# A change to a kernel

A Trainium2 kernel in raw Bass. Each change is traced through the code before it is run; then its result is given, and at the end why.

## The inputs

From the reference program:

~~~python
D_MODEL = 2048
BATCH = 1
SEQ = 512
DEPTH = 1
PLE_DIM = 256
ATT_HEADS = 16
ATT_HD = 64
ATT_W = ATT_HEADS * ATT_HD
ROT_DIM = ATT_HD // 4
ROPE_THETA = 500000.0
DILATION_CFG = ((128, 1), (512, 4), (2048, 16))
HG_HEADS = 8
HG_DK = 128
HG_DV = 128
HG_W = HG_HEADS * HG_DV
HG_F = HG_HEADS * HG_DK
HG_CHUNK = 64
MIX_W = ATT_W + HG_W
SPLITS = (ATT_W, ATT_W, ATT_W, ATT_W,
          HG_F, HG_F, HG_F, HG_W, HG_W)
IN_W = sum(SPLITS)
SPLIT_IDX = [int(i) for i in np.cumsum(SPLITS)[:-1]]
EPS = 1e-6
NEG = -1e30
DEPTH_2 = 2
HEAD_DIM = 128
RET_HEADS = 6
RET_W = RET_HEADS * HEAD_DIM
RET_CHUNK = 128
DIFF_HEADS = 4
DIFF_QK = HEAD_DIM // 2
DIFF_W = DIFF_HEADS * HEAD_DIM
Q_BLOCK = 128
LRU_W = 768
LRU_BLOCKS = 8
LRU_BW = LRU_W // LRU_BLOCKS
CONV_W = 4
LRU_C = 8.0
D_MIX = RET_W + DIFF_W + LRU_W
SPLIT_SIZES = (RET_W, RET_W, RET_W, RET_W,
               DIFF_W, DIFF_W, DIFF_W, DIFF_W,
               LRU_W, LRU_W)
D_IN = sum(SPLIT_SIZES)
def setup_inputs(seed=0):
    out = dict(first_inputs(seed))
    for name, value in second_inputs(seed + 1).items():
        if name != "x":
            out[name + "_2"] = value
    return out
def setup_inputs(seed=0):
    import zlib
    import numpy as np
    out = dict(_drawn_inputs(seed))
    spreads = {}
    factors = {'lb_fwd': 8.0,
     'lb_bwd': 8.0,
     'diff_lambda_k1_2': 2.853,
     'diff_subln_g_2': 3.597,
     'lru_ba_2': 64.0,
     'lru_bx_2': 63.673,
     'lru_conv_b_2': 3.939}
    for name, (base, spread) in spreads.items():
        noise = np.random.default_rng([zlib.crc32(name.encode()), seed]).standard_normal(out[name].shape)
        drawn = base * np.exp(spread * noise) if base else spread * noise
        out[name] = __import__('jax').numpy.asarray(drawn.astype(out[name].dtype))
    for name, factor in factors.items():
        out[name] = (out[name] * factor).astype(out[name].dtype)
    return out
~~~

## The kernel

This version passes the check below. Parts that the changes do not touch are left out, as marked.

~~~python
from contextlib import ExitStack
import numpy as np
import concourse.bass as bass
from concourse import mybir
F32 = mybir.dt.float32
F32R = mybir.dt.float32r
U8 = mybir.dt.uint8
I32 = mybir.dt.int32
ACT = mybir.ActivationFunctionType
ALU = mybir.AluOpType
AX = mybir.AxisListType
P = 128
S = 512
D = 2048
KT = D // P
# ... lines 16 to 19 left out
X_ROW = 14
PRIMED = 1
# ... lines 22 to 28 left out
PAIRS = 8
LAYERS = 2
RET_HEADS, DIF_HEADS, LRU_TILES = 6, 4, 6
LRU_BW = 96
T_PP, T_HGG, T_HG, T_ATT, T_OUT, T_PG, T_L2 = 0, 2, 10, 42, 74, 90, 106
R_LX, R_RET, R_DIF, R_LG, R_OUT, PER_LAYER = 0, 6, 30, 46, 52, 68
# ... lines 35 to 54 left out
class Tile:
    def __init__(self, c, *terms):
        self.c, self.terms = c, terms
    def plus(self, n):
        return Tile(self.c + n, *self.terms)
    def times(self, k, add=0):
        v = self.c * k + add
        for m, i in self.terms:
            v = i * (m * k) + v
        return v
    def pair(self):
        v = self.c // 2
        for m, i in self.terms:
            v = i * (m // 2) + v
        return v
    @property
    def odd(self):
        return self.c % 2
def build(nc, wt, xT, pT, pos1, pos2, par1, par2, dlam, gw, cst, idn, masks, bias, dec, cmask, out):
    ctx = ExitStack()
    with ctx:
        sems = {}
        def sb(name, shape, dt=F32):
            return ctx.enter_context(nc.sbuf_tensor(name, shape, dt))
        def sem(name):
            if name not in sems:
                sems[name] = ctx.enter_context(nc.semaphore(name))
            return sems[name]
# ... lines 83 to 87 left out
        UH = sb("u_high", [P, KT, S], F32R)
        UL = sb("u_low", [P, KT, S], F32R)
        MIX = sb("mixed", [P, KT, S])
        W = sb("work", [P, ROWS, S])
        work_at = nc.sbuf_base - ROWS * S * 4
        XW = nc.alloc_sbuf_tensor_at("next_weights", [P, 16, S], F32R, offset=work_at + E_ROW * S * 4)
        XV = nc.alloc_sbuf_tensor_at("out_weights", [P, 8, S], F32R, offset=work_at + X_ROW * S * 4)
# ... lines 95 to 102 left out
        SM = sb("small", [P, 64])
        PRIME = sb("prime", [1, len(REUSE_SIGNALS) + 1])
        Z = [ctx.enter_context(nc.psum_tensor(f"z{i}", [P, S], F32)) for i in range(2)]
        SC = [ctx.enter_context(nc.psum_tensor(f"scores{i}", [P, S], F32)) for i in range(2)]
        TP = [ctx.enter_context(nc.psum_tensor(f"turned{i}", [P, S], F32)) for i in range(2)]
        OB = ctx.enter_context(nc.psum_tensor("o_bank", [P, S], F32))
        def row(r, n=1):
            return W[:, r, :] if n == 1 else W[:, r:r + n, :]
        def view(r, off, dims):
            a = W[:]
            return bass.AP(a.tensor, r * S + off, [a.ap[0]] + dims)
        H = 0
        E = E_ROW
        SQ0, SQ1, ACC, RSTD = 32, 33, 34, 35
# ... lines 117 to 124 left out
        RA = [0, S, 2 * S - P, 3 * S - 3 * P]
        LTB, LR, LI, LA = 3, 5, 6, 7
        GW, XC = 9, 16
        SPARE = {2: SC[0], 3: SC[1]}
        PG_BANK = {2: SC[0], 3: SC[1]}
        LX_BANK = {2: SC[0], 3: SC[1], 4: TP[0], 5: TP[1]}
        XHI, XLO = (0, 8), (4, 12)
        def four(r, buf=None):
# ... lines 133 to 138 stand in the diff
        def _(sp):
            def load(t):
                sp.dma_start(RAW[:, t.odd, :], wt[t.times(1)]).then_inc(sem("w_raw1" if t.odd else "w_raw0"), 16)
            load(Tile(0))
            load(Tile(1))
            with sp.Fori(1, NT // 2) as g:
                for o in range(2):
                    t = Tile(o, (2, g))
                    sp.wait_ge(sem("l_ready"), t.times(4, -4))
# ... lines 148 to 151 left out
        def _(pool):
# ... lines 153 to 155 left out
            def low_parts(t):
                for q in range(4):
                    pool.wait_ge(sem("h_ready"), t.times(4, q + 1))
# ... lines 159 to 161 left out
            def low_parts_apart(t, x, buf=None):
                for q in range(4):
                    pool.wait_ge(sem("h_ready"), t.times(4, q + 1))
# ... lines 165 to 167 left out
            def add_residual(tiles):
                pool.wait_ge(sem("x0_loaded"), 16)
                pool.wait_ge(sem("h_loaded"), LAYERS * 64 + 64)
# ... lines 171 to 198 left out
        def _(pe):
            def quarter(t, q, gen=None, spare=None, behind=2):
                bank = Z[t.odd] if spare is None else spare
                if q == 0 and spare is None:
                    if t.c in (T_HGG, T_HGG + 1) and not t.terms:
                        pe.wait_ge(sem("e_out"), 16)
                    else:
                        pe.wait_ge(sem("z_free"), t.times(1, 1 - T_HGG - behind))
                pe.wait_ge(sem("l_ready"), t.times(4, q + 1))
                for k in range(4 * q, 4 * q + 4):
                    if gen is not None:
                        pe.wait_ge(sem("u_ready"), gen * 16 + k + 1)
                    for n, (w, u) in enumerate(((WH, UH), (WH, UL), (WL, UH))):
                        mm = pe.matmul(bank[:], w[:, k, :], u[:, k, :], start=(k == 0 and n == 0),
                                       stop=(k == KT - 1 and n == 2))
                mm.then_inc(sem("w_free"), 1)
            def three_tiles(t, gen):
                pe.wait_ge(sem("z_free"), t.times(1, -T_HGG))
                for q in range(4):
                    pe.wait_ge(sem("l_ready"), t.times(4, 8 + q + 1))
                    for k in range(4 * q, 4 * q + 4):
# ... lines 220 to 223 left out
                        for x, bank in enumerate((Z[0], Z[1], SC[0])):
                            for n, (w, u) in enumerate(((hi, UH), (hi, UL), (lo, UH))):
                                mm = pe.matmul(bank[:], w[x], u[:, k, :], start=(k == 0 and n == 0),
                                               stop=(k == KT - 1 and n == 2))
                    mm.then_inc(sem("w_free"), 3)
            def pair_step(t, k, gen):
                q = k // 4
                if k == 0:
                    pe.wait_ge(sem("z_free"), t.times(1, -T_HGG))
                if k % 4 == 0:
                    pe.wait_ge(sem("l_ready"), t.times(4, 4 + q + 1))
                pe.wait_ge(sem("u_ready"), gen * 16 + k + 1)
                c = slice((k - 4 * q) * P, (k - 4 * q + 1) * P)
                hi = [XV[:, XHI[0] + q, c], WH[:, k, :]]
                lo = [XV[:, XLO[0] + q, c], WL[:, k, :]]
                for x in range(2):
                    for n, (w, u) in enumerate(((hi, UH), (hi, UL), (lo, UH))):
                        mm = pe.matmul(Z[x][:], w[x], u[:, k, :], start=(k == 0 and n == 0),
                                       stop=(k == KT - 1 and n == 2))
                if k % 4 == 3:
                    mm.then_inc(sem("w_free"), 2)
# ... lines 245 to 250 stand in the diff
            def sum_rows_last(n):
                pe.wait_ge(sem("sq_used"), PRIMED + n + 15)
                pe.matmul(OB[:], ONES[:], row(ACC), start=True, stop=False)
                pe.wait_ge(sem("sq_ready"), n + 16)
                pe.matmul(OB[:], ONES[:], row(SQ1), start=False, stop=True).then_inc(sem("sq_used"), 1)
            def turn_v(src, wait, done):
                pe.wait_ge(*wait)
# ... lines 258 to 260 left out
            def hg_work(j, p):
                def level(n):
# ... lines 263 to 269 left out
                    if n <= 8:
                        bank = SC[n % 2]
# ... lines 272 to 287 left out
                    else:
                        pe.wait_ge(sem("hvn_ready"), j + 1)
                        pe.wait_ge(sem("hro_ready"), PRIMED + j)
                        for c in range(4):
                            bank = TP[c // 2]
# ... lines 293 to 296 left out
                if p == 1:
                    turn_v(row(VT), (sem("z_free"), j * 4 + (T_HG + 4 - T_HGG)), "hv_turned")
# ... lines 299 to 308 left out
            def att_work(j, p):
                if p == 0:
                    pe.wait_ge(sem("pte0"), PRIMED + j * 4)
                    turn_v(row(VTA), (sem("qt_ready"), j + 1), "v_turned")
# ... lines 313 to 330 left out
                if p in ATT_VALUES:
                    a = ATT_VALUES[p]
                    if a == 0:
                        pe.wait_ge(sem("att_done"), PRIMED + j)
# ... lines 335 to 403 left out
            def step(t, work=None, j=None, between={}, behind=(2, 2, 2, 2), **kw):
                for p in range(16):
                    s, q = divmod(p, 4)
                    if t is not None:
                        quarter(t.plus(s), q, behind=behind[s])
                    if work is not None:
                        WORK[work](j, p, **kw)
                    if p in between:
                        between[p]()
            pe.wait_ge(sem("p_split"), 2)
            for m in range(KT):
# ... lines 415 to 419 left out
                for k in range(2):
                    for i, (w, u) in enumerate(((WH, PH), (WH, PL), (WL, PH))):
                        mm = pe.matmul(Z[m % 2][:], w[:, 2 * n + k, :], u[:, k, :], start=(k == 0 and i == 0),
                                       stop=(k == 1 and i == 2))
                mm.then_inc(sem("w_free") if n % 2 else sem("e_even"), 1)
            for m in range(8):
                for q in range(4):
                    quarter(Tile(T_HGG + m), q, 0 if m == 0 else None, SPARE.get(m), 4 if m in (4, 5) else 2)
# ... lines 428 to 430 left out
                    sum_rows(row(ACC), OB, (sem("sq_used"), PRIMED + 16), "ss_done")
            step(Tile(T_HG))
            with pe.Fori(1, HG_HEADS) as i:
                step(Tile(T_HG, (4, i)), work="hg", j=i - 1)
            step(Tile(T_ATT), work="hg", j=HG_HEADS - 1)
            pe.wait_ge(sem("hg_done"), PRIMED + HG_HEADS)
            with pe.Fori(1, PAIRS) as i:
# ... lines 438 to 444 stand in the diff
            sum_rows_last(16)
            three_tiles(Tile(T_PG), 2)
            for m in range(3, 6):
                for q in range(4):
                    quarter(Tile(T_PG + m), q, None, PG_BANK.get(m), 4)
            with pe.Fori(3, KT // 2) as i:
                for s in range(2):
                    for q in range(4):
                        quarter(Tile(T_PG + s, (2, i)), q)
            sum_rows_last(32)
            for l in range(LAYERS):
                three_tiles(Tile(T_L2 + l * PER_LAYER), l * 2 + 3)
                for m in range(3, LRU_TILES):
                    for q in range(4):
                        quarter(Tile(T_L2 + R_LX + m, (PER_LAYER, l)), q, None, LX_BANK[m])
                        if m == 4 and q == 1:
                            sum_rows(row(ACC), OB, (sem("sq_used"), PRIMED + l * 32 + 64), "ss_done")
                step(Tile(T_L2 + R_RET, (PER_LAYER, l)), behind=(6, 6, 2, 2))
                for h in range(1, RET_HEADS + 1):
# ... lines 464 to 466 left out
                    step(Tile(T_L2 + R_RET + 4 * h, (PER_LAYER, l)), work="ret",
                         j=l * RET_HEADS + h - 1, b=h - 1)
                pe.wait_ge(sem("gate_read"), PRIMED + l * 12 + 12)
                pe.wait_ge(sem("ret_done"), l * RET_HEADS + (RET_HEADS + PRIMED))
                with pe.Fori(1, DIF_HEADS) as i:
                    step(Tile(T_L2 + R_DIF, (PER_LAYER, l), (4, i)),
                         work="dif", j=l * DIF_HEADS + i - 1)
                step(Tile(T_L2 + R_LG, (PER_LAYER, l)), work="dif", j=l * DIF_HEADS + DIF_HEADS - 1)
                for m in range(4, LRU_TILES):
# ... lines 476 to 482 stand in the diff
                sum_rows_last(l * 32 + 64)
        @block.scalar
        def _(act):
            def high(t, q, taken=None):
                n = t.plus(1)
                act.wait_ge(sem("w_raw1" if n.odd else "w_raw0"), n.pair() * 16 + 16)
                act.wait_ge(sem("w_free"), t.times(4, q + 1) if taken is None else taken)
                act.activation(WH[:, 4 * q:4 * q + 4, :],
                               RAW[:, n.odd, 512 * q:512 * q + 512].rearrange("p (k c) -> p k c", k=4),
                               ACT.Copy).then_inc(sem("h_ready"), 1)
            def high_apart(t, q, x, buf=None):
                act.wait_ge(sem("w_raw1" if t.odd else "w_raw0"), t.pair() * 16 + 16)
                act.activation(four(XHI[x] + q, buf),
                               RAW[:, t.odd, 512 * q:512 * q + 512].rearrange("p (k c) -> p k c", k=4),
                               ACT.Copy).then_inc(sem("h_ready"), 1)
            def copy(dst, src, done=None, **kw):
                i = act.activation(dst, src, ACT.Copy, **kw)
                if done:
                    i.then_inc(sem(done), 1)
            def inv_root(bank, dst, width, wait, done, out=None):
                act.wait_ge(*wait)
                act.activation(dst, bank[:], ACT.Ln, bias=CS[:, C_EPS:C_EPS + 1], scale=1.0 / width)
                act.drain()
                act.activation(dst if out is None else out, dst, ACT.Exp, scale=-0.5).then_inc(sem(done), 1)
            def gate_exp(t, src=RW, dst=TM, done="gexp"):
                act.wait_ge(sem("z_free"), t.times(1, -T_HGG + 1))
                act.activation(row(dst), row(src), ACT.Exp, scale=-1.0).then_inc(sem(done), 1)
            def gate_sigmoid(n):
# ... lines 511 to 515 left out
                act.activation(row(TM), row(TM), ACT.Exp, scale=-1.0).then_inc(sem("gexp"), 1)
            def hg_work(j, p):
# ... lines 518 to 538 left out
                if p == 13:
                    act.wait_ge(sem("hav_done"), PRIMED + j + 1)
                    act.activation(row(HSQ), OB[:], ACT.Square).then_inc(sem("hsq_ready"), 1)
# ... lines 542 to 562 left out
            def ret_work(j, p, load=None, b=None, cl=None):
                if p == 9:
                    if cl is not None:
                        act.wait_ge(sem("cl_ready"), cl)
                    for g in range(2):
                        act.wait_ge(sem("gate_done"), j * 2 + g + 1)
                        act.wait_ge(sem("scan_done"), PRIMED + j)
                        act.activation(row(LR + g), SC[g][:], ACT.Exp, bias=SM[:, 32 + 6 * g + b:33 + 6 * g + b],
                                       scale=-1.0).then_inc(sem("gate_read"), 1)
                if p == 10:
                    act.wait_ge(sem("r_ready"), j + 1)
                    act.activation(row(LA), row(LR), ACT.Exp, scale=SM[:, 44 + b:45 + b]).then_inc(sem("a_ready"), 1)
                    act.activation(MIX[:, 10 + b, :], row(LR), ACT.Exp, scale=SM[:, 50 + b:51 + b]).then_inc(sem("a_ready"), 1)
                if p == 13:
# ... lines 577 to 579 left out
                    act.activation(MIX[:, 10 + b, :], MIX[:, 10 + b, :], ACT.Exp, scale=0.5).then_inc(sem("mult_ready"), 1)
# ... lines 581 to 587 left out
                if p == 6:
                    act.wait_ge(sem("ret_done"), PRIMED + j)
                    act.wait_ge(sem("rav_done"), PRIMED + j + 1)
                    act.activation(row(NRO), OB[:], ACT.Square).then_inc(sem("rsq_ready"), 1)
                if p == 8:
                    inv_root(TP[1], row(NRO), P, (sem("rss_done"), j + 1), "rro_ready")
            def dif_work(j, p):
                if p == 0:
                    act.wait_ge(sem("dav_done"), PRIMED + j * 4)
                    act.wait_ge(sem("dv_turned"), j + 1)
                    copy(row(VN), TP[0][:], "dvn_ready")
                if p in DIF_SOFTMAX:
                    a = DIF_SOFTMAX[p]
                    w = (a + 1) * P
                    for hd in range(2):
# ... lines 603 to 605 left out
                        act.activation(row(PRB + hd)[:, 0:w], row(SMR + hd)[:, 0:w], ACT.Exp, bias=SM[:, hd:hd + 1],
                                       scale=-1.0, accum_out=SM[:, 2 + hd:3 + hd]).then_inc(sem("dexp_done"), 1)
                if p in DIF_TURN:
# ... lines 609 to 612 left out
                    copy(row(PT)[:, 0:w], TP[0][:, 0:w], "dpte")
                if p == 15:
                    act.wait_ge(sem("dif_done"), PRIMED + j)
                    act.wait_ge(sem("dav_done"), PRIMED + j * 4 + 4)
                    act.activation(row(NRO), OB[:], ACT.Square).then_inc(sem("dsq_ready"), 1)
                    inv_root(TP[1], row(NRO), P, (sem("dss_done"), j + 1), "dro_ready")
            WORK = {"hg": hg_work, "att": att_work, "ret": ret_work, "dif": dif_work}
            def step(t, gate=None, gates=None, hg=False, work=None, j=None, apart=False, between={}, **kw):
# ... lines 621 to 627 stand in the diff
                        between[p]()
                    if hg and p in (3, 7, 11):
                        gate_exp(t.plus(s), SG, SE, "sg_exp")
                    if work is not None:
                        WORK[work](j, p, **kw)
                    if gate is not None and p == 15:
                        gate_sigmoid(gate)
                    if gates is not None and q == 3:
                        gate_sigmoid(gates + s)
            def operand(t, src, scale=None, new=None, late=None, weights=True, done=None, taken=None):
                act.wait_ge(sem("w_free"), t.times(4))
                for q, (a, b) in enumerate(((0, 8), (8, 12), (12, 14), (14, 16))):
                    if late is not None and a == 14:
                        act.wait_ge(*late)
                    with act.Fori(a, b) as m:
                        if new is not None:
                            act.wait_ge(sem("h_new"), m + 1 + new)
                        if scale is None:
                            act.activation(UH[:, m, :], src[:, m, :], ACT.Copy).then_inc(sem("uh_ready"), 1)
                        else:
                            act.activation(UH[:, m, :], src[:, m, :], ACT.Copy,
                                           scale=scale[:, bass.ds(m, 1)]).then_inc(sem("uh_ready"), 1)
                    if weights:
                        high(t, q)
                    if done is not None:
                        done(q, a, b)
                    if taken is not None and q < 3:
                        high(t.plus(2), q, taken + 3 * q)
            def squares(t, n):
                for m in range(KT):
                    act.wait_ge(sem("sq_used"), PRIMED + n + max(m - 1, 0))
                    act.activation(row(SQ0 + m % 2), row(H + m), ACT.Square).then_inc(sem("sq_ready"), 1)
# ... lines 660 to 678 stand in the diff
                if last == "three":
                    for x in range(2):
                        for q in range(4):
                            high_apart(t.plus(16 + x), q, x)
                one(t.plus(15), 15, 1, n + 14, quarters=0)
                if last == "three":
                    high(t.plus(17), 0, t.times(4, 61))
                inv_root(OB, row(ACC), D, (sem("sq_used"), PRIMED + n + 16), root, ROOT[:])
                if last == "three":
                    for q in range(1, 4):
                        high(t.plus(17), q, t.times(4, 61 + q))
            def load_h(src, done):
                for g in range(4):
                    act.dma_start(W[:, H + 4 * g:H + 4 * g + 4, :], src[4 * g:4 * g + 4].rearrange("m p t -> p m t")
                                  ).then_inc(sem(done), 16)
# ... lines 694 to 696 left out
            for g in range(4):
                act.dma_start(W[:, H + 4 * g:H + 4 * g + 4, :], xT[4 * g:4 * g + 4].rearrange("m p t -> p m t")
# ... lines 699 to 703 left out
            for q in range(4):
                act.wait_ge(sem("w_raw0"), 16)
                act.activation(WH[:, 4 * q:4 * q + 4, :], RAW[:, 0, 512 * q:512 * q + 512].rearrange("p (k c) -> p k c", k=4),
                               ACT.Copy).then_inc(sem("h_ready"), 1)
# ... lines 708 to 713 left out
            for m in range(KT):
                if m % 2 == 0:
                    act.wait_ge(sem("e_even"), m // 2 + 1)
                else:
                    act.wait_ge(sem("w_free"), m // 2 + 1)
# ... lines 719 to 762 left out
            step(Tile(T_HG), hg=True, between={7: lambda: sines(2), 11: lambda: sines(3)})
            act.wait_ge(sem("tables_out"), 64)
            act.dma_start(row(CT1), tabs[0]).then_inc(sem("tab1_loaded"), 16)
            act.dma_start(row(ST1), tabs[1]).then_inc(sem("tab1_loaded"), 16)
            act.dma_start(W[:, BIAS:BIAS + 4, :], bias).then_inc(sem("tab1_loaded"), 16)
            with act.Fori(1, HG_HEADS) as i:
                step(Tile(T_HG, (4, i)), hg=True, work="hg", j=i - 1)
            step(Tile(T_ATT), gate=8, work="hg", j=HG_HEADS - 1)
# ... lines 771 to 803 stand in the diff
            high(Tile(T_PG + 2), 3, 4 * T_PG + 12)
            def pg_evict(t, s, cnt, bank=None):
                act.wait_ge(sem("sq_used"), PRIMED + cnt)
                act.wait_ge(sem("w_free"), t.times(4, 4))
                act.activation(row(SQ0 + s), (Z[s] if bank is None else bank)[:], ACT.Exp, scale=-1.0).then_inc(sem("z_free"), 1)
            def pg_square(m, s, cnt):
                act.wait_ge(sem("pg_prod"), cnt)
                act.activation(row(SQ0 + s), MIX[:, m, :], ACT.Square).then_inc(sem("sq_ready"), 1)
                act.drain()
                copy(MIX[:, m, :], MIX[:, m, :], scale=PR1[:, G_PLE:G_PLE + 16][:, bass.ds(m, 1)])
            def pg_slot(t, m, s, squares, bank=None):
                for q in range(4):
                    high(t, q)
                    if q % 2 and q // 2 < len(squares):
                        pg_square(*squares[q // 2])
                pg_evict(t, s, m + 31, bank)
# ... lines 820 to 824 left out
            with act.Fori(2, KT // 2 - 1) as i:
# ... lines 826 to 839 left out
            for l in range(LAYERS):
                three = 4 * (T_L2 + l * PER_LAYER)
# ... lines 842 to 844 left out
                for g in range(4):
                    act.dma_start(out[4 * g:4 * g + 4].rearrange("m p t -> p m t"), W[:, H + 4 * g:H + 4 * g + 4, :]
                                  ).then_inc(sem("h_stored"), 16)
                for m in range(KT):
                    act.wait_ge(sem("sq_used"), PRIMED + l * 32 + 48 + max(m - 1, 0))
                    act.activation(row(SQ0 + m % 2), row(H + m), ACT.Square).then_inc(sem("sq_ready"), 1)
                    if m == 3:
                        high(Tile(T_L2 + 2, (PER_LAYER, l)), 3, three + 12)
                act.wait_ge(sem("w_free"), three + 12)
# ... lines 854 to 856 left out
                for m in range(3, LRU_TILES):
                    for q in range(4):
                        high(Tile(T_L2 + R_LX + m, (PER_LAYER, l)), q)
                        if m == 4 and q == 2:
                            inv_root(OB, row(RSTD), D, (sem("ss_done"), l + 2), "rstd_ready")
                act.wait_ge(sem("h_stored"), l * 64 + 64)
# ... lines 863 to 866 left out
                step(Tile(T_L2 + R_RET, (PER_LAYER, l)), gate=l * 16 + 16)
                for h in range(1, RET_HEADS + 1):
                    step(Tile(T_L2 + R_RET + 4 * h, (PER_LAYER, l)), gate=l * 16 + (16 + h), work="ret", j=l * RET_HEADS + h - 1,
                         load=h if h < RET_HEADS else None, b=h - 1, cl=l + 1 if h == 1 else None)
                act.wait_ge(sem("ret_done"), PRIMED + l * RET_HEADS + RET_HEADS)
                act.wait_ge(sem("scan_done"), PRIMED + l * LRU_TILES + LRU_TILES)
                with act.Fori(1, DIF_HEADS) as i:
                    step(Tile(T_L2 + R_DIF, (PER_LAYER, l), (4, i)), gate=l * 16 + i + 22, work="dif",
                         j=l * DIF_HEADS + i - 1)
                step(Tile(T_L2 + R_LG, (PER_LAYER, l)), gates=l * 16 + 26, work="dif", j=l * DIF_HEADS + DIF_HEADS - 1)
# ... lines 877 to 902 stand in the diff
                                      ("h_new", n + POOL_LAST, 8, POOL_LAST), ("h_last", 6, 14, 16)):
                act.wait_ge(sem(name), count)
                act.dma_start(out[a:b].rearrange("m p t -> p m t"), W[:, H + a:H + b, :]).then_inc(sem("h_stored"), 16)
            act.wait_ge(sem("h_stored"), LAYERS * 64 + 96)
        @block.vector
        def _(v):
            def wait_apart(name, value):
# ... lines 910 to 912 left out
            def rstd_mul(t, dst, bank=None, taken=None):
                v.drain()
                v.wait_ge(sem("w_free"), t.times(4, 4) if taken is None else taken)
                v.tensor_tensor(dst, (Z[t.odd] if bank is None else bank)[:], row(RSTD), ALU.mult).then_inc(sem("z_free"), 1)
# ... lines 917 to 930 left out
            def rotated(t, dst, cos, sin, half, scale):
                z = Z[t.odd]
                v.drain()
                v.wait_ge(sem("w_free"), t.times(4, 4))
                v.scalar_tensor_tensor(out=row(dst), in0=z[:], scalar=scale, in1=row(cos), op0=ALU.mult, op1=ALU.mult)
                for o in range(0, P, half):
                    first = (o // half) % 2 == 0
# ... lines 938 to 940 left out
                i.then_inc(sem("z_free"), 1)
# ... lines 942 to 959 left out
            def hg_work(j, p):
                n = LEVEL_AT.get(p, 0)
                if 1 <= n <= 8:
# ... lines 963 to 976 left out
                    if n <= 7:
# ... lines 978 to 981 left out
                        v.copy_predicated(view(AT, 0, [[S + P, 4], [1, P]]), mk,
                                          SC[n % 2][:].rearrange("p (c t) -> p c t", c=4)).then_inc(sem("lv_free"), 1)
# ... lines 984 to 993 left out
            def att_work(j, p):
# ... lines 995 to 1014 left out
                if p == 15:
                    v.wait_ge(sem("av_done"), PRIMED + j * 4 + 4)
                    v.tensor_tensor(MIX[:, j + 8, :], OB[:], MIX[:, j + 8, :], ALU.mult).then_inc(sem("att_done"), 1)
# ... lines 1018 to 1086 left out
            def step(t, rot=None, scales=None, gate=None, hg=None, work=None, j=None, lru=None, take=None, fin=None, open_gate=False, between={}, **kw):
                for p in range(16):
                    s, q = divmod(p, 4)
                    if rot is not None:
                        if p in (3, 7):
                            rotated(t.plus(s), QN if p == 3 else KN, *rot, scales[s])
                        if p == 11:
                            rstd_mul(t.plus(2), row(VTA))
                    if hg is not None:
                        if p in (3, 7, 11):
                            rstd_mul(t.plus(s), row(SG))
                        if p == 15:
                            rstd_mul(t.plus(3), row(VT))
                    if lru is not None and q == 3:
                        lru_gate(t.plus(s), lru + s, s)
                    if work is not None:
                        v.drain()
                        WORK[work](j, p, **kw)
                    if p in between:
                        between[p]()
                    if hg is not None and p in (4, 8, 12):
                        v.wait_ge(sem("sg_exp"), hg * 3 + p // 4)
                        sigmoid_of(SE)
                        if p == 12:
                            v.tensor_tensor(row(Q), row(SG), row(SE), ALU.mult)
                        else:
                            d = 0 if p == 4 else 2
                            v.tensor_scalar(row(FF if p == 4 else FB), row(SE), LB[:, d + 1, :][:, hg_col(hg)],
                                            LB[:, d, :][:, hg_col(hg)], ALU.mult, ALU.add)
                    if hg is not None and p == 14:
                        hg_prepare(j if work == "hg" else None)
                    if take is not None and p == 13:
                        take_heads(take)
                    if fin is not None and p == 1:
                        v.wait_ge(sem("gexp"), fin + 1)
                        v.tensor_tensor(MIX[:, fin, :], row(RW), row(TM), ALU.mult)
                        v.drain()
                    if gate is not None and p == 15:
                        if open_gate:
                            rstd_mul(t.plus(3), row(RW))
                            bounded()
                        else:
                            gate_tile(t.plus(3), gate[0], MIX[:, gate[1], :])
            def hg_col(i):
                return bass.ds(i, 1)
            def lru_gate(t, n, b):
                gate_tile(t, n, row(RW))
                v.tensor_tensor(MIX[:, 10 + b, :], MIX[:, 10 + b, :], row(RW), ALU.mult).then_inc(sem("lru_done"), 1)
# ... lines 1135 to 1144 left out
            def low_tile(m, n, src, scale):
                v.wait_ge(sem("uh_ready"), m + 1 + n)
# ... lines 1147 to 1152 left out
            def low(n, src, scale=None, a=0, b=KT):
                with v.Fori(a, b) as m:
                    low_tile(m, n, src, scale)
            def sum_squares(n, last=True):
                def one(s, cnt, first=False):
                    v.wait_ge(sem("sq_ready"), cnt)
                    if first:
                        i = v.tensor_copy(row(ACC), row(SQ0))
                    else:
                        i = v.tensor_tensor(row(ACC), row(ACC), row(SQ0 + s), ALU.add)
                    i.then_inc(sem("sq_used"), 1)
                    v.drain()
# ... lines 1165 to 1182 left out
            def new_operand(root, n, loaded, scale=None):
                wait_apart("root_ready", root)
                v.wait_ge(sem("x0_loaded"), 16)
                v.wait_ge(sem("h_loaded"), loaded)
# ... lines 1187 to 1195 left out
            def layer_params(l):
                v.wait_ge(sem("par_loaded"), 32 * LAYERS)
                for n in range(2):
                    v.tensor_tensor(DL[:, 4 * l + 2 * n, :], DL[:, 4 * l + 2 * n, :], DL[:, 4 * l + 2 * n + 1, :], ALU.mult)
                v.drain()
                for n in range(2):
                    i = v.tensor_reduce(SM[:, 8 + n:9 + n], DL[:, 4 * l + 2 * n, :], AX.X, ALU.add)
                i.then_inc(sem("lam_dot"), 1)
                lam = PR2[:, l, LAM:LAM + 6]
                v.tensor_scalar(SM[:, 12:18], lam, -1.0, None, ALU.mult)
                v.tensor_scalar(SM[:, 24:30], lam, 0.0, None, ALU.min)
                v.tensor_scalar(SM[:, 32:44], PR2[:, l, BA:BA + 12], -1.0, None, ALU.mult)
                v.drain()
                v.tensor_tensor(SM[:, 12:18], SM[:, 12:18], lam, ALU.max).then_inc(sem("lam_abs"), 1)
                v.wait_ge(sem("lam_exp"), l * 2 + 2)
                v.tensor_tensor(SM[:, 60:61], SM[:, 11:12], SM[:, 10:11], ALU.subtract)
                v.drain()
                v.tensor_tensor(SM[:, 60:61], SM[:, 60:61], CS[:, l * 2 + C_LAM:l * 2 + C_LAM + 1], ALU.subtract)
                v.tensor_tensor(SM[:, 61:62], PR2[:, l, G2_SUB:G2_SUB + 1], CS[:, l * 2 + C_LAM + 1:l * 2 + C_LAM + 2], ALU.mult)
                v.wait_ge(sem("lam_e"), l + 1)
                e, w, w2, pl = SM[:, 18:24], SM[:, 44:50], SM[:, 50:56], SM[:, 12:18]
                v.tensor_scalar(w, e, 2.0, None, ALU.add)
                v.drain()
                v.reciprocal(w, w)
                v.drain()
                v.tensor_tensor(w, w, e, ALU.mult)
                v.drain()
                v.tensor_tensor(w2, w, w, ALU.mult)
                v.drain()
                v.tensor_scalar(pl, w2, 1.0 / 15, None, ALU.mult)
                for n in (13, 11, 9, 7, 5, 3):
                    v.drain()
                    v.scalar_tensor_tensor(out=pl, in0=pl, scalar=1.0 / n, in1=w2, op0=ALU.add, op1=ALU.mult)
                v.drain()
                v.scalar_tensor_tensor(out=pl, in0=pl, scalar=1.0, in1=w, op0=ALU.add, op1=ALU.mult)
                v.drain()
                v.scalar_tensor_tensor(out=pl, in0=pl, scalar=-2.0, in1=SM[:, 24:30], op0=ALU.mult, op1=ALU.add)
                v.drain()
                v.tensor_scalar(SM[:, 44:50], pl, 8.0, None, ALU.mult)
                v.tensor_scalar(SM[:, 50:56], pl, 16.0, None, ALU.mult).then_inc(sem("cl_ready"), 1)
# ... lines 1236 to 1296 left out
            step(Tile(T_HG), hg=0, between={5: lambda: angles(2), 9: lambda: angles(3)})
            v.wait_ge(sem("tables_out"), 64)
            v.drain()
            with v.Fori(1, HG_HEADS) as i:
                step(Tile(T_HG, (4, i)), hg=i, work="hg", j=i - 1)
                v.drain()
            v.wait_ge(sem("tab1_loaded"), 48)
            for r in (CT1, ST1):
                v.tensor_tensor(row(r), row(r), row(RSTD), ALU.mult)
            v.drain()
# ... lines 1307 to 1319 stand in the diff
            sum_squares(16, last=False)
            new_operand(1, 32, 64)
            def pg_tile(m, s, cnt):
                v.wait_ge(sem("z_free"), cnt)
                sigmoid_of(SQ0 + s)
                v.drain()
                v.tensor_tensor(MIX[:, m, :], row(SQ0 + s), MIX[:, m, :], ALU.mult).then_inc(sem("pg_prod"), 1)
            def pg_sum(s, cnt, first=False):
                v.wait_ge(sem("sq_ready"), cnt)
                if first:
                    i = v.tensor_copy(row(ACC), row(SQ0))
                else:
                    i = v.tensor_tensor(row(ACC), row(ACC), row(SQ0 + s), ALU.add)
# ... lines 1333 to 1338 left out
            for a, b, loads in ((1, 4, ()), (4, 6, (1,)), (6, 7, (2, 3))):
                for q in loads:
# ... lines 1341 to 1348 left out
            for l in range(LAYERS):
# ... lines 1350 to 1352 left out
                for m in range(LRU_TILES):
# ... lines 1354 to 1356 left out
                    rstd_mul(Tile(T_L2 + R_LX + m, (PER_LAYER, l)), row(XC + m + 1), LX_BANK.get(m),
                             4 * (T_L2 + l * PER_LAYER) + 12 if m < 3 else None)
# ... lines 1359 to 1367 left out
                step(Tile(T_L2 + R_RET, (PER_LAYER, l)), rot=(CTR, STR, 64), scales=scr, take="rqt_ready", gate=(gl, 0),
                     between={p: lambda m=m: lru_conv(m, l) for p, m in ((0, 2), (4, 3), (7, 4), (9, 5))})
                for h in range(1, RET_HEADS):
                    step(Tile(T_L2 + R_RET + 4 * h, (PER_LAYER, l)), rot=(CTR, STR, 64), scales=scr,
                         take="rqt_ready", gate=(gl + h, h), work="ret", j=l * RET_HEADS + h - 1, m=h - 1)
                step(Tile(T_L2 + R_DIF, (PER_LAYER, l)), rot=(CTD, STD, 32), scales=scd, take="dqt_ready",
                     gate=(gl + 6, 6), work="ret", j=l * RET_HEADS + RET_HEADS - 1, m=5)
                with v.Fori(1, DIF_HEADS) as i:
                    step(Tile(T_L2 + R_DIF, (PER_LAYER, l), (4, i)), rot=(CTD, STD, 32), scales=scd,
# ... lines 1377 to 1392 stand in the diff
                v.drain()
            wait_apart("root_ready", LAYERS + 2)
            with v.Fori(0, POOL_LAST) as m:
                scale_tile(m)
            v.wait_ge(sem("h_loaded"), LAYERS * 64 + 64)
            for m in range(POOL_LAST, KT, 2):
                for o in range(2):
# ... lines 1400 to 1492 left out
~~~

## The check

Each version is built for the chip and then run in the instruction-level simulator with its race detector on. The run must end, and the outputs must be finite and agree with the reference within bounds. A version can fail by a data race, a semaphore race, a deadlock, NaN or inf, wrong values, a read of memory that it has not written, or a refusal by the build. The simulator fills memory that was never written with NaN and refuses most reads of bytes that still belong to an earlier tile.

## Change 1, to the kernel above

~~~diff
--- before.py
+++ after.py
@@ -133,6 +133,7 @@
             return (XW if buf is None else buf)[:, r, :].rearrange("p (k c) -> p k c", k=4)
         PH, PL = UL[:, 12:14, :], UL[:, 14:16, :]
         ROOT = TP[1]
+        OUT_BANK = SC[0]
         LAST = [SC[0], SC[1], TP[0], OB, Z[0], Z[1]]
         block = ctx.enter_context(nc.Block())
         @block.sync
@@ -245,6 +246,10 @@
             def two_tiles(t, gen):
                 for k in range(KT):
                     pair_step(t, k, gen)
+            def third_tiles(t):
+                for s in range(2):
+                    for q in range(4):
+                        quarter(t.plus(2 + s), q, spare=None if s else OUT_BANK)
             def sum_rows(src, bank, wait, done):
                 pe.wait_ge(*wait)
                 pe.matmul(bank[:], ONES[:], src, start=True, stop=True).then_inc(sem(done), 1)
@@ -438,7 +443,8 @@
                 step(Tile(T_ATT, (4, i)), work="att", j=i - 1)
             step(None, work="att", j=PAIRS - 1, between={p: lambda p=p: pair_step(Tile(T_OUT), p - 1, 1) for p in range(1, 16)})
             pair_step(Tile(T_OUT), 15, 1)
-            with pe.Fori(1, KT // 2) as i:
+            third_tiles(Tile(T_OUT))
+            with pe.Fori(2, KT // 2) as i:
                 for s in range(2):
                     for q in range(4):
                         quarter(Tile(T_OUT + s, (2, i)), q)
@@ -476,7 +482,8 @@
                     for q in range(4):
                         quarter(Tile(T_L2 + R_LG + m, (PER_LAYER, l)), q)
                 two_tiles(Tile(T_L2 + R_OUT + l * PER_LAYER), l * 2 + 4)
-                with pe.Fori(1, KT // 2) as i:
+                third_tiles(Tile(T_L2 + R_OUT + l * PER_LAYER))
+                with pe.Fori(2, KT // 2) as i:
                     for s in range(2):
                         for q in range(4):
                             quarter(Tile(T_L2 + R_OUT + l * PER_LAYER + s, (2, i)), q)
@@ -621,7 +628,8 @@
                 for p in range(16):
                     s, q = divmod(p, 4)
                     if t is not None and apart and s == 3:
-                        high_apart(t.plus(4), q, 0, XV)
+                        for n in range(4 if q == 0 else 0):
+                            high_apart(t.plus(4), n, 0, XV)
                     elif t is not None:
                         high(t.plus(s), q)
                     if p in between:
@@ -660,19 +668,22 @@
                     if m % 4 == 3:
                         high(t, m // 4)
             def out_slots(t, n, gain, root, loads=(), last="next", pair=False):
-                def one(tt, m, s, used, first=False, quarters=4, taken=None):
+                def one(tt, m, s, used, first=False, quarters=4, taken=None, bank=None):
                     for q in range(quarters):
                         if not first:
                             high(tt, q)
                     act.wait_ge(sem("w_free"), tt.times(4, 4) if taken is None else taken)
                     act.wait_ge(sem("sq_used"), PRIMED + used)
-                    act.activation(row(SQ0 + s), Z[s][:], ACT.Square).then_inc(sem("sq_ready"), 1)
-                    copy(MIX[:, m, :], Z[s][:], "z_free", scale=gain[:, bass.ds(m, 1)])
+                    bank = Z[s] if bank is None else bank
+                    act.activation(row(SQ0 + s), bank[:], ACT.Square).then_inc(sem("sq_ready"), 1)
+                    copy(MIX[:, m, :], bank[:], "z_free", scale=gain[:, bass.ds(m, 1)])
                 for s in range(2):
                     one(t.plus(s), s, s, n, s == 0 or pair, taken=t.times(4, 8) if pair else None)
                     if loads:
                         loads[s]()
-                with act.Fori(1, KT // 2 - 1) as i:
+                for s in range(2):
+                    one(t.plus(2 + s), 2 + s, s, n + s + 1, bank=None if s else OUT_BANK)
+                with act.Fori(2, KT // 2 - 1) as i:
                     for s in range(2):
                         one(Tile(t.c + s, *t.terms, (2, i)), i * 2 + s, s, i * 2 + n + s - 1)
                 one(t.plus(14), 14, 0, n + 13)
@@ -771,33 +782,30 @@
             act.wait_ge(sem("hg_done"), PRIMED + HG_HEADS)
             with act.Fori(1, PAIRS - 1) as i:
                 step(Tile(T_ATT, (4, i)), gate=i + 8, work="att", j=i - 1)
-            step(Tile(T_OUT - 4), gate=PAIRS + 7, work="att", j=PAIRS - 2, apart=True)
-            def finished_tiles(p):
-                if p == 0:
-                    act.wait_ge(sem("w_free"), 4 * T_OUT)
+            def operand_quarter(q):
+                high(Tile(T_OUT), q, 4 * T_OUT + q - 3)
+                if q == 2:
+                    act.wait_ge(sem("att_done"), PRIMED + 4)
+                if q == 3:
                     act.wait_ge(sem("att_done"), PRIMED + PAIRS - 1)
-                for m in range(2 * p, min(2 * p + 2, 15)):
+                for m in range(4 * q, min(4 * q + 4, 15)):
                     copy(UH[:, m, :], MIX[:, m, :], "uh_ready")
-                if p in (0, 1, 3, 5):
-                    q = (0, 1, 3, 5).index(p)
-                    high(Tile(T_OUT), q, 4 * T_OUT)
-                if p in (9, 13):
-                    q = (9, 13).index(p)
-                    high(Tile(T_OUT + 1), q, 4 * T_OUT + 2 * q + 2)
-            step(None, work="att", j=PAIRS - 1, between={p: lambda p=p: finished_tiles(p) for p in range(15)})
+            def next_output(q):
+                high(Tile(T_OUT + 1), q, 4 * T_OUT + 2 * q + 2)
+            step(Tile(T_OUT - 4), gate=PAIRS + 7, work="att", j=PAIRS - 2, apart=True,
+                 between={p: lambda q=q: operand_quarter(q) for p, q in ((13, 0), (14, 1), (15, 2))})
+            step(None, work="att", j=PAIRS - 1, between={0: lambda: operand_quarter(3),
+                 **{p: lambda q=q: next_output(q) for p, q in ((5, 0), (9, 1), (13, 2))}})
             act.wait_ge(sem("att_done"), PRIMED + PAIRS)
             copy(UH[:, 15, :], MIX[:, 15, :], "uh_ready")
-            for q in (2, 3):
-                high(Tile(T_OUT + 1), q, 4 * T_OUT + 2 * q + 2)
             def layer_params(l):
                 for n in range(2):
                     act.wait_ge(sem("lam_dot"), l + 1)
                     act.activation(SM[:, 10 + n:11 + n], SM[:, 8 + n:9 + n], ACT.Exp).then_inc(sem("lam_exp"), 1)
                 act.wait_ge(sem("lam_abs"), l + 1)
                 act.activation(SM[:, 18:24], SM[:, 12:18], ACT.Exp, scale=-1.0).then_inc(sem("lam_e"), 1)
-            layer_params(0)
             out_slots(Tile(T_OUT), 16, PR1[:, G_POST:G_POST + 16], "root_ready",
-                      (lambda: load_h(xT, "h_loaded"), lambda: None), last="three", pair=True)
+                      (lambda: None, lambda: (next_output(3), load_h(xT, "h_loaded"), layer_params(0))), last="three", pair=True)
             def load_e(q, a, b):
                 act.dma_start(MIX[:, a:b, :], e_dram[a:b].rearrange("m p t -> p m t")).then_inc(sem(f"e{q}_loaded"), 16)
             operand(Tile(T_PG), W[:, H:H + 16, :], new=0, weights=False, done=load_e, taken=4 * T_PG + 3)
@@ -877,26 +885,30 @@
                 t = Tile(T_L2 + R_OUT + l * PER_LAYER)
                 for q in range(4):
                     high(t.plus(-2), q)
+                for q in range(4):
+                    high_apart(t, q, 0, XV)
                 gate_sigmoid(l * 16 + 30)
                 for q in range(4):
-                    high_apart(t, q, 0, XV)
-                for q in range(4):
                     high(t, q, t.times(4, q - 3))
-                act.wait_ge(sem("lru_done"), l * 6 + 5)
-                act.wait_ge(sem("w_free"), t.times(4))
-                for a, b in ((0, 8), (8, 15), (15, 16)):
-                    if a == 15:
-                        act.wait_ge(sem("lru_done"), l * 6 + 6)
-                    with act.Fori(a, b) as m:
-                        act.activation(UH[:, m, :], MIX[:, m, :], ACT.Copy).then_inc(sem("uh_ready"), 1)
-                    if a == 0:
+                    if q == 3:
                         gate_sigmoid(l * 16 + 31)
-                for q in range(4):
+                    if q >= 2:
+                        act.wait_ge(sem("lru_done"), l * 6 + (2 if q == 2 else 5))
+                    for m in range(4 * q, min(4 * q + 4, 15)):
+                        copy(UH[:, m, :], MIX[:, m, :], "uh_ready")
+                act.wait_ge(sem("lru_done"), l * 6 + 6)
+                copy(UH[:, 15, :], MIX[:, 15, :], "uh_ready")
+                def next_output(q):
                     high(t.plus(1), q, t.times(4, 2 * q + 2))
-                if l + 1 < LAYERS:
-                    layer_params(l + 1)
+                for q in range(3):
+                    next_output(q)
+                def behind_second():
+                    next_output(3)
+                    load_h(out, "h_loaded")
+                    if l + 1 < LAYERS:
+                        layer_params(l + 1)
                 out_slots(Tile(T_L2 + R_OUT, (PER_LAYER, l)), l * 32 + 64, PR2[:, l, G2_POST:G2_POST + 16], "root_ready",
-                          loads=(lambda: act.wait_ge(sem("h_stored"), l * 64 + 64), lambda: load_h(out, "h_loaded")),
+                          loads=(lambda: act.wait_ge(sem("h_stored"), l * 64 + 64), behind_second),
                           last="three" if l + 1 < LAYERS else "none", pair=True)
             n = LAYERS * 16 + 16
             for name, count, a, b in (("h_new", n + 4, 0, 4), ("h_new", n + 8, 4, 8), ("h_last", 2, 10, 12), ("h_last", 4, 12, 14),
@@ -1307,13 +1319,14 @@
             tb = (CT1, ST1, 32)
             sc1 = (ATT_HD ** -0.5, 1.0)
             step(Tile(T_ATT), rot=tb, scales=sc1, take="qt_ready", gate=(8, 8), work="hg", j=HG_HEADS - 1)
-            def low_pair(p):
-                for m in range(2 * p, min(2 * p + 2, 15)):
+            def low_quarter(q):
+                for m in range(4 * q, min(4 * q + 4, 15)):
                     low_tile(m, 16, MIX[:], None)
             with v.Fori(1, PAIRS - 1) as i:
                 step(Tile(T_ATT, (4, i)), rot=tb, scales=sc1, take="qt_ready", gate=(i + 8, i + 8), work="att", j=i - 1)
-            step(Tile(T_OUT - 4), rot=tb, scales=sc1, take="qt_ready", gate=(15, 15), open_gate=True, work="att", j=PAIRS - 2)
-            step(None, work="att", j=PAIRS - 1, fin=15, between={p: lambda p=p: low_pair(p) for p in range(8)})
+            step(Tile(T_OUT - 4), rot=tb, scales=sc1, take="qt_ready", gate=(15, 15), open_gate=True, work="att", j=PAIRS - 2,
+                 between={14: lambda: low_quarter(0), 15: lambda: low_quarter(1)})
+            step(None, work="att", j=PAIRS - 1, fin=15, between={0: lambda: low_quarter(2), 2: lambda: low_quarter(3)})
             v.drain()
             low_tile(15, 16, MIX[:], None)
             layer_params(0)
@@ -1377,16 +1390,16 @@
                          take="dqt_ready", gate=(gl + i + 6, i + 6), work="dif", j=l * DIF_HEADS + i - 1, m=i + 5)
                 step(Tile(T_L2 + R_LG, (PER_LAYER, l)), work="dif", j=l * DIF_HEADS + DIF_HEADS - 1, m=9, lru=gl + 10)
                 lru_gate(Tile(T_L2 + R_LG + 4, (PER_LAYER, l)), gl + 14, 4)
+                low(l * 32 + 64, MIX[:], b=8)
                 rstd_mul(Tile(T_L2 + R_LG + 5, (PER_LAYER, l)), row(RW))
-                low(l * 32 + 64, MIX[:], b=3)
                 bounded()
-                low(l * 32 + 64, MIX[:], a=3, b=8)
+                low(l * 32 + 64, MIX[:], a=8, b=12)
                 v.drain()
                 v.wait_ge(sem("gexp"), gl + 16)
                 v.tensor_tensor(row(RW), row(RW), row(TM), ALU.mult)
                 v.drain()
                 v.tensor_tensor(MIX[:, 15, :], MIX[:, 15, :], row(RW), ALU.mult).then_inc(sem("lru_done"), 1)
-                low(l * 32 + 64, MIX[:], a=8)
+                low(l * 32 + 64, MIX[:], a=12)
                 if l + 1 < LAYERS:
                     layer_params(l + 1)
                 sum_squares(l * 32 + 64, last=False)
~~~

### Trace

1. Hunks, in order.
 - `OUT_BANK = SC[0]` names a PSUM bank.
 - PE gains `third_tiles`: output tile 2 goes to SC[0] and tile 3 to Z[1]. Both output loops now start at 2.
 - Scalar `step(apart=True)` converts all four XV quarters at p=12.
 - `out_slots` evicts tiles 2 and 3 outside the loop, and `one` takes a bank.
 - The first output operand (UH copies and WH quarters) moves to p=13, 14, 15 and the next p=0. `next_output` moves to p=5, 9, 13 and behind tile 1. `load_h` and `layer_params` move there too.
 - The per-layer output block is reordered the same way.
 - Vector runs low parts by quarter. In the layers, low 0..7 comes before the last gate and low 8..11 before the last product.

2. PE banks. `quarter(t.plus(2), q, spare=OUT_BANK)` skips the `z_free` wait. Does anything still use SC[0]? `pair_step(..., 15, 1)` waits `u_ready` 16+16. Vector makes its part for tile 15 with `low_tile(15, ...)`, after its own att work and after `uh_ready`, which Scalar gives only after `att_done` PRIMED+8. So the last score reads are behind PE. In the layers the same chain runs through `lru_done` and `low(..., a=12)`, after dif work. Different banks from Z[0] and Z[1] rule out a collision with the evictions.

3. Tile 3 has `t.odd`=1, hence Z[1], and waits `z_free` ≥ T_OUT+3-1-T_HGG. That is every tile through T_OUT+1 evicted. Tile 4, in Z[0], requires tiles through T_OUT+2, so the SC[0] eviction counts in sequence. Tile 15 follows the old rule. The next SC[0] writer is `three_tiles`, which waits `z_free` for every earlier tile, including tile 2.

4. `out_slots` counts, n=16. Tiles 0 and 1 wait `sq_used` PRIMED+16. New tiles 2 and 3 wait n+s+1 = 17, 18. The old loop gave i*2+n+s-1 = 17, 18 at i=1. The loop from i=2 gives 19, 20, and tile 13 (i=6, s=1) gives n+12. MIX indices are 2 and 3, so none is skipped or doubled. Tile 2 waits `w_free` 4t+12. `pair_step` leaves 4t+8 and tile 2 adds four: equal.

5. Weight order on `h_ready`. Scalar emits T_OUT-1 (p=8..11), T_OUT apart (p=12), T_OUT+1 by `high(Tile(T_OUT), q)`, T_OUT+2 by `next_output`, then T_OUT+3 by `high` in tile 2. That is the previous order, so Pool's counts hold. Quarter q of WH is overwritten after `w_free` 4*T_OUT+q-3 = 4*(T_OUT-1)+q+1: PE has finished that quarter of T_OUT-1. `next_output(q)` waits 4*T_OUT+2q+2, exactly what `mm.then_inc(sem("w_free"), 2)` gives after quarter q.

6. UH and UL. Are they overwritten under PE? Copies m=4q..4q+3 follow the same `w_free` wait, and that quarter of T_OUT-1 is the last reader of those k. Vector's UL write follows `uh_ready`, so it inherits the order. Sources: q=0, 1 read MIX 0..7 after `hg_done` PRIMED+8. q=2 needs heads j=0..3, wait PRIMED+4. q=3 reads 12..14, j≤6, wait PRIMED+7. Tile 15 waits PRIMED+8. All match `MIX[:, j + 8, :]`.

7. Deadlock in the attention tail. Scalar p=13, 14, 15 wait for PE's quarters at p=12, 13, 14, one slot behind the ordinary same-slot wait. Vector p=14 needs Scalar's p=13 copies and p=15 needs p=14; both copies are issued before Scalar's work of those slots. Vector p=15 does att work (`att_done`) before `low_quarter(1)`, and its gate comes after. Scalar's q=3 copies at p=0 need only that `att_done`. Vector p=2 needs them. PE pair k=3 runs at p=4, Scalar asks for it at p=5; k=7 at p=8 for p=9; k=11 at p=12 for p=13. No cycle shows.

8. `next_output(3)` now sits after tile 1. PE's tile 2 quarter 3 needs it. Scalar reaches it after evicting tiles 0 and 1, which need only `w_free` 4t+8 and `sq_used` PRIMED+n. Vector meanwhile sits in `layer_params` waiting `lam_exp`, and does not increment `sq_used`. Tile 1 waits n, not n+1, so Scalar gets to `layer_params` and frees Vector before tile 2 asks for n+1.

9. `load_h` writes rows 0..15; XV begins at row 14. Its last reader is pair k=15, and tile 0's `taken=t.times(4, 8)` covers it. In the layers the `h_stored` wait still precedes it.

10. XV written earlier. Rows 14..21 now fill at p=12. Attention of the last pair already ran beside a full XV, and RW is read by `fin` beside it, so those rows are disjoint. The table rows and their last reads are in left-out lines, though Vector's K rotation is at p=7.

11. Layer block. `high_apart` now precedes `gate_sigmoid(30)`. Could it hit Vector's dif work at p=15? Scalar's last wait there (`dss_done`) does not cover Vector's final read of NRO. But NRO is used in ret work while rows 17..21 are in use for convolution data, so it lies outside 17..21. Rows 14 to 16 cannot be settled from printed lines.

12. Layer operand. q=2 waits only `lru_done` l*6+2, yet it copies MIX 9, the last dif head, which Vector finishes at p=15 after the fourth `lru_done`. Is that unordered? `gate_sigmoid(l*16+30)` comes earlier on Scalar and consumes what Vector computes in `lru_gate(..., 4)`, issued after that work and behind the `v.drain()` of `rstd_mul`. Its wait is in left-out lines, but the gate data requires one. MIX 6..8 are covered by `dif_done` PRIMED+j. q=3 takes 12..14 with `lru_done` 5, and tile 15 with 6.

13. Layer cycle check. Vector `low(b=8)` needs `uh_ready` for 0..7, given after `w_free` 4t-3 and 4t-2. PE's tile t-1 needs `z_free` through LG+3, already given. Then `rstd_mul` and `bounded` free `gate_sigmoid(31)`. Vector's 8..11 were copied before it, `gexp` reaches gl+16, and `lru_done` 6 releases tile 15. It ends.

14. Weighing. No count, bank or order fails in printed lines. The riskiest access is the unguarded PE write of SC[0] for tile 2, closed by `pe.wait_ge(sem("u_ready"), gen * 16 + k + 1)` at k=15. What remains are the earlier XV writes against hidden row numbers. The expectation is a pass.

Verdict before the run: it passes the check (chance of passing: 82 in 100).

### Result

The version passed the check. It also gave the right result on a Trainium2 chip.

## Why change 1 passed

A near version read memory that it had not written, or went out of bounds:

~~~text
RuntimeError: Attempt to read data for sbuf tensor out_weights_50 (id: 14) accessed memory that's potentially conflicting with
  - work (line 78, 
~~~

From that version to this one:

~~~diff
--- before.py
+++ after.py
@@ -629,5 +629,6 @@
                     s, q = divmod(p, 4)
                     if t is not None and apart and s == 3:
-                        high_apart(t.plus(4), q, 0, XV)
+                        for n in range(4 if q == 0 else 0):
+                            high_apart(t.plus(4), n, 0, XV)
                     elif t is not None:
                         high(t.plus(s), q)
~~~

The tightest place is the order of increments on `h_ready`. Pool converts low parts strictly by count: for the separate operand it waits `h_ready` at `t.times(4, q + 1)`, which is 4*T_OUT+1 to +4. These values mean "XV quarter q is written" only if Scalar's four XV increments come consecutively.

`for n in range(4 if q == 0 else 0):` issues all four at p=12, ahead of `operand_quarter(0)` at p=13, which also increments `h_ready` through `high`. The counts are then +1 to +4 for XV and +5 to +7 for WH quarters 0 to 2, with +8 at p=0 of the next step.

The near version put XV quarter q at p=12+q. Its order was XV0 (+1), XV1 (+2), WH0 (+3), XV2 (+4), WH1 (+5), XV3 (+6), WH2 (+7). Pool's wait for +3 could be met by WH0 before XV quarter 2 was written. The message fits: a read of `out_weights` found bytes still belonging to `work`, the tensor it is laid over. Likely the reader is Pool's low-part instruction; the message names none, and that body is left out. The rule comes from the code: a counting wait does not know which instruction incremented it.

The trace in hindsight. The forecast was right. Step 5 decided it: XV at p=12, then the T_OUT+1 quarters, keeps Pool's counts. It did not name the interleaving that would break them, and step 14 ranked the SC[0] write as riskiest instead.

Step 7, "need only that `att_done`": `operand_quarter(3)` first issues `high` with a `w_free` wait of 4*T_OUT, as step 6 implies.

Step 10, "Rows 14..21 now fill at p=12": Scalar writes only rows 14 to 17 there; the low half is Pool's.

Steps 10 and 11 rested on left-out row numbers, and step 11's place for NRO was a guess. Step 12 rested on the unseen wait in `gate_sigmoid`. The pass settles these overlaps and orders for the simulator; the separate chip run shows only a right result.

To carry over. When conversions sharing one counting semaphore are moved or interleaved, list every increment in issue order and check that each value a consumer waits for still comes from the write it needs.
